# A change to a kernel

A Trainium2 kernel in Tile. Each change is traced through the code before it is run; then its result is given, and at the end why.

## The inputs

From the reference program:

~~~python
D_MODEL = 2048
BATCH = 1
SEQ = 256
DEPTH = 2
HEAD_DIM = 128
ATTN_WIDTH = D_MODEL // 2
N_Q_HEADS = ATTN_WIDTH // HEAD_DIM
N_KV_HEADS = max(1, N_Q_HEADS // 4)
GQA_GROUP = N_Q_HEADS // N_KV_HEADS
KV_WIDTH = N_KV_HEADS * HEAD_DIM
WINDOW = 128
BLOCK = 128
GMLP_WIDTH = D_MODEL - ATTN_WIDTH
GMLP_HEAD_DIM = 128
N_GMLP_HEADS = GMLP_WIDTH // GMLP_HEAD_DIM
CHUNK = 128
IN_WIDTH = ATTN_WIDTH + 2 * KV_WIDTH + 2 * GMLP_WIDTH
D_FF = 5632
CONV_WIDTH = 3
ROPE_THETA = 10000.0
EPS = 1e-6
MASK_VALUE = -1e30
DEPTH_2 = 1
CTX_LEN = 256
GRID_W = 64
N_MOD = 6
D_MIX = D_MODEL
HY_W = D_MIX // 2
HY_GROUPS = 8
HY_ORDER = 2
HY_PROJ = (HY_ORDER + 1) * HY_W
HY_CONV = 3
HY_POS_EMB = 33
HY_FILT_H = 64
HY_TARGET = 1e-2
HY_FAST = 0.3
HY_SLOW = 1.5
SSD_W = D_MIX - HY_W
SSD_HEADDIM = 64
SSD_HEADS = SSD_W // SSD_HEADDIM
SSD_GROUPS = 2
SSD_HPG = SSD_HEADS // SSD_GROUPS
SSD_STATE = 128
SSD_CONV = 3
SSD_CHUNK = 128
SSD_XBC = SSD_W + 2 * SSD_GROUPS * SSD_STATE
def setup_inputs(seed=0):
    out = dict(first_inputs(seed))
    for name, value in second_inputs(seed + 1).items():
        if name != "x":
            out[name + "_2"] = value
    return out
def setup_inputs(seed=0):
    import zlib
    import numpy as np
    out = dict(_drawn_inputs(seed))
    spreads = {}
    factors = {'norm1_g': 3.058,
     'q_norm_g': 8.0,
     'k_norm_g': 8.0,
     'sink': 8.0,
     'sgu_ln_g': 8.0,
     'sgu_ln_b': 8.0,
     'b_s': 7.067,
     'attn_out_g': 5.664,
     'sgu_out_g': 5.943,
     'norm2_g': 5.311,
     'conv_b': 8.0,
     'ctx_2': 6.403,
     'c_ctx_2': 8.0,
     'norm1_w_2': 11.172,
     'hy_conv_b_2': 37.171,
     'filt_freq_2': 2.672,
     'hy_norm_w_2': 56.856,
     'ssd_conv_b_2': 64.0,
     'ssd_d_2': 64.0,
     'ssd_norm_w_2': 56.0,
     'norm2_w_2': 11.215}
    for name, (base, spread) in spreads.items():
        noise = np.random.default_rng([zlib.crc32(name.encode()), seed]).standard_normal(out[name].shape)
        drawn = base * np.exp(spread * noise) if base else spread * noise
        out[name] = jnp.asarray(drawn.astype(out[name].dtype))
    for name, factor in factors.items():
        out[name] = (out[name] * factor).astype(out[name].dtype)
    return out
~~~

## The kernel

This version passes the check below. Parts that the changes do not touch are left out, as marked.

~~~python
import math
from contextlib import ExitStack
import numpy as np
import concourse.bass as bass
import concourse.tile as tile
from concourse import mybir
F32 = mybir.dt.float32
F32R = mybir.dt.float32r
ALU = mybir.AluOpType
AF = mybir.ActivationFunctionType
AX = mybir.AxisListType
PSUM = bass.MemoryType.PSUM
P = 128
T = 256
D = 2048
KT = D // P
NH = 8
FF_T = 44
EPS = 1e-6
UNIT = 16
HALF = 8
# ... lines 22 to 26 left out
LO_BUFS = 4
HI_AHEAD = 4
# ... lines 29 to 34 stand in the diff
LEAD_DOWN = 2
DOWN_MERGED = True
# ... lines 37 to 43 left out
def order_a(m_list, k_list):
    ks = [k for m in m_list for k in k_list]
    ms = [m for m in m_list for k in k_list]
    return ks, ms
# ... lines 48 to 55 left out
def block1_orders(l):
    allk = list(range(KT))
# ... lines 58 to 64 left out
    for a, b in FFN_PIECES:
        ms = [m for j in range(a, b) for m in (j, FF_T + j)]
        out.append(("w_up", l) + order_m(ms, allk, LEAD_UP if a == 0 else 0))
        out.append(("w_down", l) + order_m(list(range(16)), list(range(a, b)), LEAD_DOWN))
    return out
# ... lines 70 to 76 stand in the diff
    out.append(("w_out_2", 0) + order_a(list(range(WO_FIRST)), list(range(8, 16))))
    out.append(("w_out_2", 0) + order_a(list(range(WO_FIRST)), list(range(8))))
    out.append(("w_out_2", 0) + order_a(list(range(WO_FIRST, 16)), list(range(8, 16)) + list(range(8))))
# ... lines 80 to 108 left out
def host(inp):
# ... lines 110 to 156 left out
    fw3 = f["filt_w3_2"][0].reshape(64, 2, 2, 8, P).transpose(0, 3, 1, 2, 4)
# ... lines 158 to 166 left out
def constants():
# ... lines 168 to 175 left out
    i = np.arange(T)[:, None]
    j = np.arange(T)[None, :]
    m = np.where(np.abs(i - j) <= 128, 0.0, -1e30).astype(np.float32)
# ... lines 179 to 199 stand in the diff
    j2 = np.arange(T)[:, None]
    l2 = np.arange(T + 1)[None, :]
    tri = np.stack([j2 <= l2 - 1, j2 >= l2]).astype(np.float32)
    o["tri"] = np.ascontiguousarray(tri.reshape(2, 2, P, T + 1).transpose(2, 0, 1, 3))
    return o
def wait(n):
    for _ in range(n):
        yield
def late(n, g):
    yield from wait(n)
# ... lines 210 to 214 left out
class Stream:
# ... lines 216 to 218 left out
        self.raw = {}
# ... lines 220 to 224 left out
        self.cur_id = -1
        self.off = HALF
        self.halves = {}
        self.limit = 1 << 30
# ... lines 229 to 231 left out
            t = self.k.p_raw.tile([P, UNIT * P], F32, tag="raw", name="raw")
# ... lines 233 to 242 left out
    def emit_hi(self):
        u, half = divmod(self.hi_done, 2)
# ... lines 245 to 248 left out
        hi = self.k.p_hi.tile([P, HALF, P], F32R, tag="hi", name="hi")
        self.k.nc.scalar.copy(out=hi.rearrange("p a b -> p (a b)"), in_=sl)
# ... lines 251 to 253 left out
    def emit_lo(self):
        if self.lo_done >= 2 * self.units:
            return False
        u, half = divmod(self.lo_done, 2)
        hi, sl = self.his.pop(self.lo_done)
        lo = self.k.p_lo.tile([P, HALF, P], F32R, tag="lo", name="lo")
# ... lines 260 to 269 left out
    def prefetch(self, cur):
        while self.hi_done < min(cur + HI_AHEAD, self.limit):
            if not self.emit_hi():
                break
        while self.lo_done < min(cur + LO_AHEAD, self.limit, self.hi_done):
            if not self.emit_lo():
                break
# ... lines 277 to 281 left out
        self.off = 0
    def tile(self, n=1):
        if self.off == HALF:
            self.advance()
        if self.off % 4 == 0:
            self.k.tick()
        o = self.off
        self.off += n
        hi, lo = self.cur
        return (
            hi[:, o:o + n].rearrange("p a b -> p (a b)"),
            lo[:, o:o + n].rearrange("p a b -> p (a b)"),
        )
class Prog:
    def __init__(self, tc, i, o, ctx):
# ... lines 297 to 300 left out
        self.ctx = ctx
        self.gens = []
# ... lines 303 to 309 stand in the diff
        return g
    def tick(self):
        for g in list(self.gens):
            try:
                next(g)
            except StopIteration:
                self.gens.remove(g)
    def drain(self, g=None):
        n = 0
        while self.gens if g is None else g in self.gens:
            self.tick()
            n += 1
            assert n < 10000
    def until(self, *names):
        while not all(n in self.flags for n in names):
            yield
    def need(self, act, k):
        n = 0
        while k in act.pend:
# ... lines 329 to 331 left out
    def setup(self, units):
        self.p_const = self.pool("const")
        self.p_raw = self.pool("raw", bufs=RAW_BUFS)
        self.p_hi = self.pool("hi", bufs=HI_BUFS)
        self.p_lo = self.pool("lo", bufs=LO_BUFS)
        self.p_act = self.pool("act")
        self.p_mm = self.pool("mm", bufs=MM_BUFS, space=PSUM)
        self.p_aux = self.pool("aux", bufs=8 - MM_BUFS, space=PSUM)
        self.x = self.p_act.tile([P, KT, T], F32, name="x")
        self.u = [Act(self.p_act.tile([P, KT, 2, T], F32R, name=f"u{n}")) for n in range(2)]
        c = self.p_const
        self.pv = c.tile([P, PV["_n"]], F32, name="pv")
        self.ident = c.tile([P, P], F32, name="ident")
        self.ones = c.tile([P, P], F32, name="ones")
        self.eps = c.tile([P, 1], F32, name="eps")
        self.warm = c.tile([P, 1], F32, name="warm")
        self.acc = c.tile([P, T], F32, name="acc")
        self.vx = c.tile([P, T], F32, name="vx")
        self.rx = c.tile([P, T], F32, name="rx")
        self.vn = c.tile([P, 2], F32, name="vn")
        self.rn = c.tile([P, 2], F32, name="rn")
        self.mod = c.tile([P, 2, 96, 2], F32, name="mod")
        self.hdn = c.tile([64, T], F32, name="hdn")
        self.st = Stream(self, units)
    def col(self, name, j=0):
        o, n = PV[name]
        return self.pv[:, o + j:o + j + 1]
    def mmps(self):
        return self.p_mm.tile([P, 512], F32, tag="mm", name="mm")
    def aux(self):
        return self.p_aux.tile([P, 512], F32, tag="aux", name="aux")
    def mm3(self, d, hi, lo, act, k, first, last):
        nc = self.nc
        self.need(act, k)
        a = act.t[:, k]
        nc.tensor.matmul(d, lhsT=hi, rhs=a[:, 0], start=first, stop=False)
        nc.tensor.matmul(d, lhsT=hi, rhs=a[:, 1], start=False, stop=False)
        nc.tensor.matmul(d, lhsT=lo, rhs=a[:, 0], start=False, stop=last)
    def mm_a(self, ps, act, k, first, last, merged=False, dst=0):
        nc = self.nc
        hi, lo = self.st.tile()
# ... lines 373 to 377 left out
        nc.tensor.matmul(ps, lhsT=hi, rhs=a.rearrange("p a b -> p (a b)"), start=first, stop=False)
# ... lines 379 to 381 left out
        hi, lo = self.st.tile(n)
# ... lines 383 to 390 left out
    def gemm_a(self, act, ks=range(KT), merged=False):
        return self.gemm_m(1, act, ks, merged)[0]
# ... lines 393 to 399 left out
    def put_hi(self, act, k, src, scale=None):
# ... lines 401 to 406 left out
    def put_lo(self, act, k, src, scale=None):
# ... lines 408 to 420 left out
        s = pool.tile([P, T], F32, tag="sq", name="sq", bufs=2)
# ... lines 422 to 426 left out
    def norm(self, name, r, acc, n, v=None, nat=None):
        nc = self.nc
        self.flags.discard(name)
        ps = self.aux()
        nc.tensor.matmul(ps[:, :T], lhsT=self.ones, rhs=acc, start=True, stop=True)
        w = T
        if nat is not None:
            for h in range(2):
                nc.tensor.matmul(
                    ps[:, T + h:T + h + 1], lhsT=acc[:, h * P:(h + 1) * P], rhs=self.ones[:, 0:1], start=True, stop=True
                )
        yield
        nc.scalar.activation(out=r, in_=ps[:, :T], func=AF.Sqrt, scale=1.0 / n, bias=self.eps)
        if nat is not None:
            rn, vn = nat
            nc.scalar.activation(out=rn, in_=ps[:, T:T + 2], func=AF.Sqrt, scale=1.0 / n, bias=self.eps)
            nc.vector.tensor_scalar(
                out=vn, in0=ps[:, T:T + 2], scalar1=1.0 / n, scalar2=EPS, op0=ALU.mult, op1=ALU.add
            )
        if v is not None:
            nc.vector.tensor_scalar(out=v, in0=ps[:, :T], scalar1=1.0 / n, scalar2=EPS, op0=ALU.mult, op1=ALU.add)
        yield
        nc.vector.reciprocal(out=r, in_=r)
        if nat is not None:
            nc.vector.reciprocal(out=rn, in_=rn)
        self.flags.add(name)
# ... lines 453 to 471 left out
        self.st.limit = 1
        self.add(self.first_norm())
    def first_norm(self):
# ... lines 475 to 483 left out
        self.st.limit = 1 << 30
# ... lines 485 to 494 left out
        yield from wait(2)
        yield from self.norm("nx", self.rx, self.acc, D, v=self.vx, nat=(self.rn, self.vn))
    def mixer(self, l, ps0):
        nc = self.nc
        u0, u1 = self.u
        with ExitStack() as ctx:
# ... lines 501 to 517 left out
            def qk(ps, h, is_q):
# ... lines 519 to 523 left out
                yield from wait(2)
# ... lines 525 to 536 left out
                yield from wait(2)
# ... lines 538 to 553 left out
                yield from wait(2)
# ... lines 555 to 565 left out
            def quad(g, b):
# ... lines 567 to 589 left out
                yield from wait(2)
# ... lines 591 to 595 left out
                yield from wait(2)
# ... lines 597 to 602 left out
                yield from wait(2)
# ... lines 604 to 611 left out
                yield from wait(2)
# ... lines 613 to 644 left out
            def attention():
# ... lines 646 to 648 left out
                yield from wait(2)
# ... lines 650 to 660 left out
                yield from wait(2)
# ... lines 662 to 676 left out
            def gv_ev(pss, n):
# ... lines 678 to 695 left out
                yield from wait(2)
# ... lines 697 to 706 left out
            def gu_ev(ps, h):
# ... lines 708 to 713 left out
                yield from wait(2)
                nc.scalar.activation(out=s, in_=s, func=AF.Gelu_apprx_tanh)
                while fl("ln") not in self.flags:
                    yield
                    if fl("ln") in self.flags:
                        yield from wait(2)
# ... lines 720 to 732 left out
                yield from wait(2)
# ... lines 734 to 739 left out
                if h == NH - 1:
                    yield from wait(2)
                    yield from self.norm(fl("rs"), accs, accs, NH * P)
            u1.pend = set(range(KT))
            def consts():
                if l == 0:
                    yield from wait(5)
# ... lines 747 to 754 left out
                yield from wait(6 if l == 0 else 2)
# ... lines 756 to 784 left out
            def wo_ev(ps, m):
# ... lines 786 to 791 left out
                yield from wait(2)
# ... lines 793 to 812 left out
            self.drain()
            return pss
    def ffn(self, l, next_gain, ps0):
        nc = self.nc
        u0, u1 = self.u
        with ExitStack() as ctx:
            p = self.pool(f"ffn{l}", ctx=ctx)
            self.add(self.ada(p, l))
            def up_ev(ps, c, res, j):
# ... lines 822 to 825 left out
                yield from wait(2)
# ... lines 827 to 839 left out
                if len(res) == 1:
                    yield from wait(2)
# ... lines 842 to 847 left out
                yield from wait(2)
# ... lines 849 to 851 left out
            def down_ev(ps, m, last):
# ... lines 853 to 858 left out
                yield from wait(2)
# ... lines 860 to 895 left out
            self.drain()
            return pss
    def ada(self, p, l):
# ... lines 899 to 916 left out
        yield from wait(8)
# ... lines 918 to 953 left out
    def ctx_stats(self, p):
# ... lines 955 to 968 left out
        yield from wait(2)
        yield from self.norm("nc", self.accc, self.accc, D)
    def ctx_norm(self, p):
        nc = self.nc
        u0 = self.u[0]
# ... lines 974 to 976 left out
        for q in range(4):
# ... lines 978 to 981 left out
            for k in range(4):
                t = p.tile([P, T], F32, tag="ct", name="ct", bufs=2)
                nc.vector.tensor_tensor(out=t, in0=cx[:, k], in1=self.accc, op=ALU.mult)
                yield from wait(2)
# ... lines 986 to 992 left out
    def filter_mlp(self, p):
        nc = self.nc
        fw = p.tile([64, 131], F32, name="fw")
        ft = p.tile([33, T], F32, name="ft")
        nc.sync.dma_start(out=fw, in_=self.i["fw12"])
        nc.sync.dma_start(out=ft, in_=self.i["feats"])
        yield from wait(16)
        src = ft
        for n in range(2):
# ... lines 1002 to 1020 left out
            dst = y if n == 0 else self.hdn
# ... lines 1022 to 1024 left out
            yield from wait(2)
    def conv(self, ps, c, pre, a, rows):
# ... lines 1027 to 1037 left out
        )
        nc.vector.scalar_tensor_tensor(
# ... lines 1040 to 1056 stand in the diff
                        out=t, in0=t, scalar1=g[:, k:k + 1], scalar2=sh[:, k:k + 1], op0=ALU.mult, op1=ALU.add
                    )
                ts[k] = t
            if 1 <= k <= KT:
# ... lines 1061 to 1072 stand in the diff
            with ExitStack() as ctx2:
                pp = self.pool("hy", ctx=ctx2)
                self.hyena(pp, g1, held)
    def ssd(self, pp, g1):
        nc = self.nc
        u0, u1 = self.u
        st_ = self.st
        xs = pp.tile([P, 8, T], F32, name="xs")
        cT = pp.tile([P, 2, T], F32, name="cT")
        bT = pp.tile([P, 2, T], F32, name="bT")
# ... lines 1083 to 1089 stand in the diff
            gl = pc.tile([P, KT], F32, name="gl")
            shl = pc.tile([P, KT], F32, name="shl")
# ... lines 1092 to 1106 stand in the diff
            xcn = pc.tile([P, 2, 8 * P], F32, name="xcn")
            dt4 = pc.tile([P, 4, 32], F32, name="dt4")
            dta = pc.tile([P, 4, 32], F32, name="dta")
            wct = pc.tile([P, 2, 32], F32, name="wct")
            def lat_ev(ps, m):
                if m < 8:
                    dst = xs[:, m]
                elif m < 10:
                    dst = bT[:, m - 8]
                else:
                    dst = cT[:, m - 10]
                yield from self.conv(ps[:, :T], m, "ssd", dst, 4)
                yield
                nc.scalar.activation(out=dst, in_=dst, func=AF.Silu)
                self.flags.add(f"lat{m}")
            def ctx_ev(ps, m):
                a = pc.tile([P, T], F32, tag="ca", name="ca", bufs=2)
# ... lines 1124 to 1130 stand in the diff
                yield
                dst = xcn[:, :, m * P:(m + 1) * P] if m < 8 else bcn[:, :, m - 8]
                nc.scalar.copy(out=dst, in_=q[:, :T].rearrange("p (a b) -> p a b", a=2))
                self.flags.add(f"ctx{m}")
            def dt_gen():
# ... lines 1136 to 1139 left out
                nc.vector.tensor_tensor(out=wdl, in0=wd, in1=wdh.bitcast(F32), op=ALU.subtract)
                yield
# ... lines 1142 to 1156 stand in the diff
                    out=pre, in0=q[:, :P].rearrange("p (a b) -> p a b", a=4),
                    in1=dtv[:, 0:32].unsqueeze(1).to_broadcast([P, 4, 32]), op=ALU.add,
# ... lines 1159 to 1204 left out
                nc.vector.tensor_tensor(out=wct, in0=wct, in1=dt4[:, 2:4], op=ALU.mult)
                b = self.aux()
# ... lines 1207 to 1213 stand in the diff
                for d in range(2):
                    pss = [self.mmps(), self.mmps()]
                    for s in range(2):
                        xw = pc.tile([P, 16, 64], F32, tag="xw", name="xw", bufs=1)
                        nc.vector.tensor_tensor(
# ... lines 1219 to 1225 stand in the diff
                                start=s == 0, stop=s == 1,
                            )
# ... lines 1228 to 1253 stand in the diff
                    self.mm3(pl[:, T:], hi, lo, u0, k, k == 0, False)
                    self.mm3(pl[:, :T], hi, lo, u1, k, False, k == KT - 1)
# ... lines 1256 to 1262 left out
            self.drain()
        with ExitStack() as ctx3:
            pc = self.pool("lat", ctx=ctx3)
# ... lines 1266 to 1268 left out
            def prep():
# ... lines 1270 to 1275 left out
                for g in range(2):
                    for s in range(2):
# ... lines 1278 to 1284 left out
                        for d, o0, o1, l0, l1, sh in parts:
                            nc.vector.tensor_tensor(
                                out=gm[:, g, d, o0:o1], in0=a[:, l0:l1], in1=tri[:, d, s, l0 + sh:l1 + sh], op=ALU.mult
                            )
# ... lines 1289 to 1300 stand in the diff
                    .unsqueeze(3).to_broadcast([32, 2, 2, 64]),
                )
                parts = ((0, 0, 0, T, 0), (0, 1, P, T, T), (1, 0, 0, P, 0), (1, 1, 0, T, P))
                def bc(hh):
                    h = 2 * j + hh
# ... lines 1306 to 1323 stand in the diff
                    h = 2 * j + hh
                    for d, s, l0, l1, off in parts:
# ... lines 1326 to 1337 left out
                a0 = bc(0)
                yield
# ... lines 1340 to 1364 stand in the diff
                nc.vector.tensor_tensor(out=ef[:, :T], in0=ef[:, :T], in1=ef[:, T:], op=ALU.add)
                nc.vector.scalar_tensor_tensor(
# ... lines 1367 to 1373 stand in the diff
                z = pc.tile([P, T], F32, tag="z", name="z", bufs=2)
                nc.scalar.activation(out=z, in_=ps[:, :T], func=AF.Silu)
# ... lines 1376 to 1382 left out
                if j % 4 == 3:
# ... lines 1384 to 1386 left out
                    for i in range(4 * g, 4 * g + 4):
# ... lines 1388 to 1392 left out
                        self.put_hi(u0, 8 + i, y)
                        yield
# ... lines 1395 to 1464 stand in the diff
            yield from self.conv(ps[:, :T], i * 8 + c, "hy", a, 4)
# ... lines 1466 to 1520 stand in the diff
            yield
# ... lines 1522 to 1528 stand in the diff
                ps = held.pop(0) if held else self.gemm_a(u1, merged=True)
                self.add(convs(ps, c, i, cres[c]))
                if i == 0 and c + 1 < 8:
                    self.tick()
# ... lines 1533 to 1539 stand in the diff
                    prev = cur if c >= 1 else None
                    cur = self.add(hy(c, fres[c], cres[c]))
# ... lines 1542 to 1553 left out
        for m in range(nf):
            for k in range(8, 16):
                hi, lo = self.st.tile()
                self.mm3(pss[m], hi, lo, u0, k, k == 8 and m % 2 == 0, False)
        for m in range(nf):
            for k in range(8):
                hi, lo = self.st.tile()
# ... lines 1561 to 1569 left out
        self.drain()
    def mlp(self):
        nc = self.nc
        u0, u1 = self.u
        with ExitStack() as ctx:
            p = self.pool("mlp", ctx=ctx)
            g2 = p.tile([P, KT], F32, name="g2")
            gl = p.tile([P, KT], F32, name="gl2")
            shl = p.tile([P, KT], F32, name="shl2")
# ... lines 1579 to 1585 stand in the diff
                s = p.tile([P, T], F32, tag="s", name="s", bufs=4)
                nc.scalar.copy(out=c1, in_=ps[:, T:])
# ... lines 1588 to 1590 left out
                yield from wait(2)
# ... lines 1592 to 1594 left out
            def down_ev(ps, m, last):
# ... lines 1596 to 1600 left out
                if last:
                    yield from wait(2 if m < 15 else 0)
# ... lines 1603 to 1619 left out
            self.drain()
# ... lines 1621 to 1629 left out
def program(tc, i, o, stop=None):
# ... lines 1631 to 1637 stand in the diff
                ps = k.mixer(l, ps)
# ... lines 1639 to 1659 left out
~~~

## The check

Each version is built for the chip and then run in the instruction-level simulator with its race detector on. The run must end, and the outputs must be finite and agree with the reference within bounds. A version can fail by a data race, a semaphore race, a deadlock, NaN or inf, wrong values, a read of memory that it has not written, or a refusal by the build. The simulator fills memory that was never written with NaN and refuses most reads of bytes that still belong to an earlier tile. Tile gives a tile its slot at its first write; tiles of one tag take their slots in the order in which the code first writes them, while other ready work may be reordered; a deadlock over slots is found when the kernel is built. The race detector takes semaphore waits and drains, with what follows from them, as order. Queue order serves between TensorE's matmuls and transposes, except in the row-tile case below; on another engine it does not order a compute instruction's write after an earlier compute instruction's read, whatever the distance. It also counts as data races, when nothing orders them, two engines on one PSUM bank and 32-partition quadrant, reads included; two matmuls from different row tiles of one tiling mode into one bank and quadrant; and two Pool instructions in which different Q7 cores both read or both write the same 16 partitions, the cores being counted from each operand's start partition. A wait on an engine's compute instruction covers its earlier compute instructions. Most reads of SBUF or PSUM bytes last written under another tensor's name are refused, padding included.

## Change 1, to the kernel above

~~~diff
--- before.py
+++ after.py
@@ -29,6 +29,14 @@
 LO_AHEAD = 3
 MM_BUFS = 5
 WO_FIRST = 8
+HY_0 = 7
+FILT_W = 3
+FILT_1 = 10
+ST_W = 3
+CTX_W = 5
+CTX_FIRST = 4
+UNITS = 542 + CTX_FIRST
+HY = (2, 0, 4, 1, 2)
 LEAD_IN = (4, 2)
 LEAD_O = 3
 LEAD_UP = 2
@@ -70,7 +78,8 @@
 def block2_orders():
     allk = list(range(KT))
     out = []
-    out.append(("w_in_2", 0) + order_a([32, 33] + list(range(24, 32)) + [34, 35], allk))
+    first = [32, 33] + list(range(24, 24 + CTX_FIRST))
+    out.append(("w_in_2", 0) + order_a(first + first + list(range(24 + CTX_FIRST, 32)) + [34, 35], allk))
     out.append(("w_zg", 0) + order_a(list(range(8)), allk))
     hy = [m for c in range(8) for m in (c, 8 + c, 16 + c)]
     out.append(("w_in_2", 0) + order_a(hy, allk))
@@ -179,21 +188,22 @@
     o["mask"] = np.ascontiguousarray(m.reshape(2, P, T).transpose(1, 0, 2))
     o["ident"] = np.eye(P, dtype=np.float32)
     L = T
-    w = 2 * np.pi * (np.arange(L) + 0.5) / (2 * L)
+    w = 2 * np.pi * (np.arange(P) + 0.5) / (2 * L)
     ph = np.arange(L)[:, None] * w[None, :]
     cs = np.concatenate([np.cos(ph), np.sin(ph)], 1)
-    o["dft"] = np.ascontiguousarray(cs.reshape(2, P, 512).transpose(1, 0, 2)).astype(np.float32)
-    ics = np.concatenate([np.cos(ph).T, np.sin(ph).T], 0) / L
-    o["idft"] = np.ascontiguousarray(ics.reshape(4, P, L).transpose(1, 0, 2)).astype(np.float32)
+    o["dft"] = np.ascontiguousarray(cs.reshape(P, 2, 2 * P)).astype(np.float32)
+    ics = np.stack([np.cos(ph).T, np.sin(ph).T], 1) / L
+    o["idft"] = np.ascontiguousarray(ics.reshape(P, 2, P, 2).transpose(0, 3, 1, 2)).astype(np.float32)
+    par = np.concatenate([np.arange(0, L, 2), np.arange(1, L, 2)])
     t = np.linspace(0.0, 1.0, L, dtype=np.float32)[:, None]
     ww = np.float32(2.0 * math.pi) * np.arange(L, dtype=np.float32)[:, None] / np.float32(L)
     fr = np.linspace(1e-4, 15, 16, dtype=np.float32)[None, :]
     a = (fr * ww).astype(np.float32).astype(np.float64)
     feats = np.concatenate([t, np.cos(a), -np.sin(a)], 1).astype(np.float32)
-    o["feats"] = np.ascontiguousarray(feats.T)
+    o["feats"] = np.ascontiguousarray(feats.T[:, par])
     dl = np.linspace(math.log(1e-2) / 1.5, math.log(1e-2) / 0.3, 1024, dtype=np.float32)
     win = np.exp((-t * np.abs(dl)).astype(np.float32).astype(np.float64)).astype(np.float32)
-    win = win.reshape(2, P, 8, P).transpose(1, 2, 0, 3)
+    win = win[par].reshape(2, P, 8, P).transpose(1, 2, 0, 3)
     wz = win.copy()
     wz[0, :, 0] = 0.0
     o["win"] = np.ascontiguousarray(np.stack([win, wz], 3))
@@ -303,7 +313,7 @@
         self.flags = set()
         self.rate = 0.0
     def pool(self, name, bufs=1, space=None, ctx=None):
-        kw = {"space": space} if space is not None else {}
+        kw = {"space": space} if space is not None else {"reuse_waits": "tile"}
         return (ctx or self.ctx).enter_context(self.tc.tile_pool(name=name, bufs=bufs, **kw))
     def add(self, g):
         self.gens.append(g)
@@ -1040,17 +1050,20 @@
             out=av[:, :, 0:w - 1], in0=pv[:, :, 1:w], scalar=self.col(f"{pre}_w2", c), in1=av[:, :, 0:w - 1],
             op0=ALU.mult, op1=ALU.add,
         )
-    def norm_all(self, p, act, g, sh, burst, per):
+    def norm_all(self, p, act, g, sh, burst):
         nc = self.nc
         act.pend = set(range(KT))
+        if not burst:
+            yield from wait(3)
         for _ in self.norm("nx", self.rx, self.acc, D):
-            pass
+            if not burst:
+                yield
         ts = {}
         for k in range(KT + 2):
             if k < KT:
                 t = p.tile([P, T], F32, tag="t2", name="t2", bufs=4)
                 nc.vector.tensor_tensor(out=t, in0=self.x[:, k], in1=self.rx, op=ALU.mult)
-                if k % 3 != 2:
+                if k % 3 != 2 or not burst:
                     nc.scalar.activation(out=t, in_=t, func=AF.Identity, scale=g[:, k:k + 1], bias=sh[:, k:k + 1])
                 else:
                     nc.vector.tensor_scalar(
@@ -1061,12 +1074,13 @@
                 self.put_hi(act, k - 1, ts[k - 1])
             if k >= 2:
                 self.put_lo(act, k - 2, ts.pop(k - 2))
-            if k >= burst and (k - burst) % per == 0:
+            if k >= burst:
                 yield
     def block2(self):
         with ExitStack() as ctx:
             p = self.pool("b2", ctx=ctx)
             g1 = p.tile([P, KT], F32, name="g1")
+            self.dft = p.tile([P, 2, 2 * P], F32, name="dft")
             with ExitStack() as ctx2:
                 pp = self.pool("ssd", ctx=ctx2)
                 held = self.ssd(pp, g1)
@@ -1083,7 +1097,8 @@
         st = pp.tile([P, 2, 2, 512], F32, name="st")
         dtl = pp.tile([P, 2, 32], F32, name="dtl")
         acs = pp.tile([P, 2, 32], F32, name="acs")
-        acT = pp.tile([32, T], F32, name="acT")
+        acT = pp.tile([32, 2, T], F32R, name="acT")
+        eye = pp.tile([32, 32], F32R, name="eye")
         tri = pp.tile([P, 2, 2, T + 1], F32, name="tri")
         with ExitStack() as ctx3:
             pc = self.pool("ctx", ctx=ctx3)
@@ -1092,15 +1107,13 @@
             self.gain(0, 1, "norm1_w", gl)
             self.modulation(0, 0, shl)
             self.modulation(0, 2, g1)
-            st_.limit = st_.cur_id + 1 + 4
-            st_.prefetch(st_.cur_id + 1)
-            self.add(self.norm_all(pc, u1, gl, shl, 3, 2))
-            self.tick()
+            self.add(self.norm_all(pc, u1, gl, shl, 0))
             wd = pc.tile([P, KT, 32], F32, tag="xw", name="wd", bufs=1)
             dtv = pc.tile([P, 64], F32, name="dtv")
             nc.scalar.dma_start(out=wd, in_=self.i["wdt"])
             nc.scalar.dma_start(out=dtv, in_=self.i["dtv"])
             nc.scalar.dma_start(out=tri, in_=self.i["tri"])
+            nc.scalar.dma_start(out=self.dft, in_=self.i["dft"])
             wdh = pc.tile([P, KT, 32], F32R, name="wdh")
             wdl = pc.tile([P, KT, 32], F32R, name="wdl")
             bcn = pc.tile([P, 2, 2, P], F32, name="bcn")
@@ -1124,7 +1137,7 @@
                 yield from self.conv(ps[:, :T], m, "ssd", a, 1)
                 yield
                 nc.scalar.activation(out=a, in_=a, func=AF.Silu)
-                yield from wait(2)
+                yield from wait(CTX_W)
                 q = self.aux()
                 for b in range(2):
                     nc.tensor.transpose(q[:, b * P:(b + 1) * P], a[:, b * P:(b + 1) * P], self.ident)
@@ -1142,15 +1155,17 @@
                 yield
                 q = self.aux()
                 for n, act in ((0, u1), (1, u0)):
-                    for b in range(2):
-                        d = q[:, (2 * n + b) * 32:(2 * n + b + 1) * 32]
-                        for k in range(KT):
-                            ah = act.t[:, k, 0, b * P:(b + 1) * P]
-                            al = act.t[:, k, 1, b * P:(b + 1) * P]
-                            nc.tensor.matmul(d, lhsT=ah, rhs=wdh[:, k], start=k == 0, stop=False)
-                            nc.tensor.matmul(d, lhsT=ah, rhs=wdl[:, k], start=False, stop=False)
-                            nc.tensor.matmul(d, lhsT=al, rhs=wdh[:, k], start=False, stop=k == KT - 1)
-                        yield
+                    for k in range(KT):
+                        self.mm3(q[:32, n * T:(n + 1) * T], wdh[:, k], wdl[:, k], act, k, k == 0, k == KT - 1)
+                        if k % 8 == 7:
+                            yield
+                dtr = pc.tile([32, 4 * P], F32, tag="xw", name="dtr", bufs=1)
+                nc.scalar.copy(out=dtr, in_=q[:32])
+                yield from wait(2)
+                q = self.aux()
+                for n in range(4):
+                    nc.tensor.transpose(q[:, n * 32:(n + 1) * 32], dtr[:, n * P:(n + 1) * P], self.ident[:32, :32])
+                yield
                 sp = lambda nm: pc.tile([P, 4, 32], F32, tag=nm, name=nm, bufs=1)
                 pre, e, w, z = sp("pre"), sp("e"), sp("w"), sp("z")
                 nc.vector.tensor_tensor(
@@ -1207,7 +1222,10 @@
                 for lt in range(2):
                     nc.tensor.transpose(b[:32, lt * P:(lt + 1) * P], acs[:, lt], self.ident)
                 yield
-                nc.vector.tensor_copy(out=acT, in_=b[:32, :T])
+                nc.scalar.copy(out=acT[:, 0], in_=b[:32, :T])
+                nc.scalar.copy(out=eye, in_=self.ident[:32, :32])
+                yield
+                nc.vector.tensor_tensor(out=acT[:, 1], in0=b[:32, :T], in1=acT[:, 0].bitcast(F32), op=ALU.subtract)
                 self.flags.add("dt")
             def states():
                 yield from self.until("dt", *[f"ctx{m}" for m in range(10)])
@@ -1219,7 +1237,7 @@
                             out=xw, in0=xcn[:, s].rearrange("p (h d) -> p h d", h=16),
                             in1=wct[:, s, d * 16:d * 16 + 16].unsqueeze(2).to_broadcast([P, 16, 64]), op=ALU.mult,
                         )
-                        yield from wait(2)
+                        yield from wait(ST_W)
                         for g in range(2):
                             nc.tensor.matmul(
                                 pss[g], lhsT=bcn[:, s, g], rhs=xw[:, 8 * g:8 * g + 8].rearrange("p a b -> p (a b)"),
@@ -1228,26 +1246,14 @@
                         yield
                     for g in range(2):
                         nc.scalar.copy(out=st[:, d, g], in_=pss[g])
-            views = []
-            for m in (8, 9):
-                ps = self.mmps()
-                for k in range(KT):
-                    hi, lo = st_.tile()
-                    views.append((hi, lo))
-                    self.mm3(ps[:, :T], hi, lo, u0, k, k == 0, k == KT - 1)
-                self.add(ctx_ev(ps, m))
-            for j, m in enumerate((8, 9)):
-                ps = self.mmps()
-                for k in range(KT):
-                    hi, lo = views[j * KT + k]
-                    self.mm3(ps[:, :T], hi, lo, u1, k, k == 0, k == KT - 1)
-                    if k % 4 == 3:
-                        self.tick()
-                self.add(lat_ev(ps, m))
-            views = None
-            st_.limit = 1 << 30
-            self.add(dt_gen())
-            for m in range(8):
+            first = [8, 9] + list(range(CTX_FIRST))
+            for m in first:
+                self.add(ctx_ev(self.gemm_a(u0, merged=True), m))
+            for n, m in enumerate(first):
+                self.add(lat_ev(self.gemm_a(u1, merged=True), m))
+                if n == 0:
+                    self.add(dt_gen())
+            for m in range(CTX_FIRST, 8):
                 pl = self.mmps()
                 for k in range(KT):
                     hi, lo = st_.tile()
@@ -1289,12 +1295,11 @@
                     for s in range(2):
                         yield from trans(s, g)
                     self.flags.add(f"prep{g}")
-            def pair(j):
+            def pair(j, bank):
                 g = j // 4
-                yield from self.until(f"prep{g}")
-                py = self.mmps()
-                po = self.mmps()
-                sel = pc.tile([32, 2, P], F32, tag="sel", name="sel", bufs=1)
+                yield from self.until(f"prep{g}", *([f"half{j - 1}"] if j else []))
+                py = bank[:, T:]
+                sel = pc.tile([32, 2, P], F32R, tag="sel", name="sel", bufs=1)
                 nc.vector.tensor_copy(
                     out=sel.rearrange("p d (h m) -> p d h m", h=2),
                     in_=self.ident[:32, 0:32].rearrange("p (d h) -> p d h", d=2)[:, :, 2 * j:2 * j + 2]
@@ -1306,18 +1311,19 @@
                     a = self.aux()
                     for d in range(2):
                         r = d * 16 + h
-                        nc.tensor.matmul(
-                            a[:, d * T:(d + 1) * T], lhsT=self.ident[:32, r:r + 1].to_broadcast([32, P]), rhs=acT,
-                            start=True, stop=True,
-                        )
+                        for n in range(2):
+                            nc.tensor.matmul(
+                                a[:, d * T:(d + 1) * T], lhsT=eye[:, r:r + 1].to_broadcast([32, P]), rhs=acT[:, n],
+                                start=n == 0, stop=n == 1,
+                            )
                     return a
                 def diff(hh, a):
                     h = 2 * j + hh
                     e = pc.tile([P, 2, 384], F32, tag="e", name="e", bufs=2)
                     for d, s, l0, l1, off in parts:
-                        nc.vector.tensor_scalar(
-                            out=e[:, d, off:off + l1 - l0], in0=a[:, d * T + l0:d * T + l1],
-                            scalar1=acs[:, s, d * 16 + h:d * 16 + h + 1], scalar2=0.0, op0=ALU.subtract, op1=ALU.min,
+                        nc.scalar.activation(
+                            out=e[:, d, off:off + l1 - l0], in_=a[:, d * T + l0:d * T + l1], func=AF.Relu,
+                            scale=-1.0, bias=acs[:, s, d * 16 + h:d * 16 + h + 1],
                         )
                     return e
                 def weigh(hh, e):
@@ -1340,25 +1346,31 @@
                 e0 = diff(0, a0)
                 a1 = bc(1)
                 yield
-                nc.scalar.activation(out=e0, in_=e0, func=AF.Exp)
+                nc.scalar.activation(out=e0, in_=e0, func=AF.Exp, scale=-1.0)
                 e1 = diff(1, a1)
+                po = self.mmps()
                 for d in range(2):
                     nc.tensor.matmul(
                         po[:, d * T:(d + 1) * T], lhsT=st[:, d, g, (j % 4) * P:(j % 4 + 1) * P], rhs=cT[:, g],
                         start=True, stop=True,
                     )
                 yield
-                nc.scalar.activation(out=e1, in_=e1, func=AF.Exp)
+                nc.scalar.activation(out=e1, in_=e1, func=AF.Exp, scale=-1.0)
                 weigh(0, e0)
                 a = self.aux()
                 for d in range(2):
-                    nc.tensor.matmul(a[:, d * T:(d + 1) * T], lhsT=sel[:, d], rhs=acT, start=True, stop=True)
-                yield
+                    for n in range(2):
+                        nc.tensor.matmul(
+                            a[:, d * T:(d + 1) * T], lhsT=sel[:, d], rhs=acT[:, n], start=n == 0, stop=n == 1
+                        )
+                yield
+                self.flags.add(f"half{j}")
                 weigh(1, e1)
                 ef = pc.tile([P, 512], F32, tag="ef", name="ef", bufs=1)
                 nc.scalar.activation(out=ef, in_=a, func=AF.Exp)
+                yield
                 mix(0, e0)
-                yield from wait(2)
+                yield
                 mix(1, e1)
                 x = xs[:, j]
                 nc.vector.tensor_tensor(out=ef, in0=po, in1=ef, op=ALU.mult)
@@ -1367,7 +1379,7 @@
                     out=x, in0=x, scalar=self.col("ssd_d", j), in1=ef[:, :T], op0=ALU.mult, op1=ALU.add
                 )
                 yield
-                nc.vector.tensor_tensor(out=x, in0=py[:, :T], in1=x, op=ALU.add)
+                nc.vector.tensor_tensor(out=x, in0=py, in1=x, op=ALU.add)
                 self.flags.add(f"pair{j}")
             def zg_ev(ps, j):
                 g = j // 4
@@ -1395,70 +1407,75 @@
                         self.put_lo(u0, 8 + i, y)
             u0.pend = set(range(KT))
             self.add(prep())
-            prev = None
             for j in range(8):
-                if prev is not None:
-                    self.drain(prev)
-                prev = self.add(pair(j))
                 ps = zps if j == 0 else self.gemm_a(u1, merged=True)
+                while j >= 2 and f"pair{j - 2}" not in self.flags:
+                    self.tick()
+                self.add(pair(j, ps))
                 self.add(zg_ev(ps, j))
             held = [self.gemm_a(u1, merged=True) for _ in range(2)]
             self.drain()
         return held
+    def filt(self, pp, c, res):
+        nc = self.nc
+        dft = self.dft
+        f3 = pp.tile([64, 512], F32, tag="f3", name="f3", bufs=1)
+        wn = pp.tile([P, 2, 2 * P], F32, tag="wn", name="wn", bufs=1)
+        nc.sync.dma_start(out=f3, in_=self.i["fw3"][:, c])
+        nc.sync.dma_start(out=wn, in_=self.i["win"][:, c].rearrange("p t d c -> p t (d c)"))
+        yield from wait(FILT_1 if c == 0 else 4)
+        hw = pp.tile([P, 2, 2, 2, P], F32, tag="hw", name="hw", bufs=1)
+        pm = pp.tile([P, 2, 2, 2, P], F32, tag="pm", name="pm", bufs=1)
+        kf = pp.tile([P, 2, 2, 2, P], F32, tag="kf", name="kf", bufs=3)
+        rn = pp.tile([P, 2], F32, tag="rn", name="rn", bufs=3)
+        for t in range(2):
+            a = self.aux()
+            nc.tensor.matmul(a, lhsT=self.hdn[:, t * P:(t + 1) * P], rhs=f3, start=True, stop=True)
+            yield
+            nc.vector.tensor_tensor(
+                out=hw[:, t].rearrange("p o d c -> p o (d c)"), in0=a.rearrange("p (o x) -> p o x", o=2),
+                in1=wn[:, t].unsqueeze(1).to_broadcast([P, 2, 2 * P]), op=ALU.mult,
+            )
+        nc.vector.tensor_tensor(out=pm[:, 0], in0=hw[:, :, :, 0], in1=hw[:, :, :, 1], op=ALU.add)
+        nc.vector.tensor_tensor(out=pm[:, 1], in0=hw[:, :, :, 0], in1=hw[:, :, :, 1], op=ALU.subtract)
+        yield
+        nc.scalar.activation(
+            out=hw.rearrange("p t o d c -> p (t o d c)"), in_=hw.rearrange("p t o d c -> p (t o d c)"), func=AF.Abs
+        )
+        yield from wait(FILT_W)
+        a = self.aux()
+        for o in range(2):
+            for n in range(4):
+                nc.tensor.matmul(
+                    a[:, o:o + 1], lhsT=hw[:, n // 2, o, n % 2], rhs=self.ones[:, 0:1], start=n == 0, stop=n == 3
+                )
+        yield
+        nc.vector.tensor_scalar(out=rn, in0=a[:, 0:2], scalar1=EPS, scalar2=None, op0=ALU.add)
+        nc.vector.reciprocal(out=rn, in_=rn)
+        for cs in range(2):
+            a = self.aux()
+            for t in range(2):
+                nc.tensor.matmul(
+                    a[:, t * T:(t + 1) * T], lhsT=dft[:, t, cs * P:(cs + 1) * P],
+                    rhs=pm[:, cs, t].rearrange("p o c -> p (o c)"), start=True, stop=True,
+                )
+            yield
+            ke = pp.tile([P, T], F32, tag="ke", name="ke", bufs=1)
+            nc.scalar.copy(out=ke, in_=a[:, :T])
+            yield
+            for half, op in ((0, ALU.add), (1, ALU.subtract)):
+                nc.vector.tensor_tensor(
+                    out=kf[:, cs, half].rearrange("p o c -> p (o c)"), in0=ke, in1=a[:, T:], op=op
+                )
+        res.append(kf)
+        res.append(rn)
+        self.flags.add(f"filt{c}")
     def hyena(self, pp, g1, held):
         nc = self.nc
         u0, u1 = self.u
-        dft = pp.tile([P, 2, 512], F32, name="dft")
-        idft = pp.tile([P, 4, T], F32, name="idft")
-        nc.scalar.dma_start(out=dft, in_=self.i["dft"])
+        dft = self.dft
+        idft = pp.tile([P, 2, 2, P], F32, name="idft")
         nc.scalar.dma_start(out=idft, in_=self.i["idft"])
-        def filt(c, res):
-            f3 = pp.tile([64, 512], F32, tag="f3", name="f3", bufs=1)
-            wn = pp.tile([P, 2, 2 * P], F32, tag="wn", name="wn", bufs=1)
-            nc.sync.dma_start(out=f3, in_=self.i["fw3"][:, c])
-            nc.sync.dma_start(out=wn, in_=self.i["win"][:, c].rearrange("p t d c -> p t (d c)"))
-            yield from wait(10 if c == 0 else 4)
-            hw = pp.tile([P, 2, 2, 2, P], F32, tag="hw", name="hw", bufs=1)
-            pm = pp.tile([P, 2, 2, 2, P], F32, tag="pm", name="pm", bufs=1)
-            kf = pp.tile([P, 2, 2, 2, P], F32, tag="kf", name="kf", bufs=3)
-            rn = pp.tile([P, 2], F32, tag="rn", name="rn", bufs=3)
-            for t in range(2):
-                a = self.aux()
-                nc.tensor.matmul(a, lhsT=self.hdn[:, t * P:(t + 1) * P], rhs=f3, start=True, stop=True)
-                yield
-                nc.vector.tensor_tensor(
-                    out=hw[:, t].rearrange("p o d c -> p o (d c)"), in0=a.rearrange("p (o x) -> p o x", o=2),
-                    in1=wn[:, t].unsqueeze(1).to_broadcast([P, 2, 2 * P]), op=ALU.mult,
-                )
-            nc.vector.tensor_tensor(out=pm[:, 0], in0=hw[:, :, :, 0], in1=hw[:, :, :, 1], op=ALU.add)
-            nc.vector.tensor_tensor(out=pm[:, 1], in0=hw[:, :, :, 0], in1=hw[:, :, :, 1], op=ALU.subtract)
-            yield
-            nc.scalar.activation(
-                out=hw.rearrange("p t o d c -> p (t o d c)"), in_=hw.rearrange("p t o d c -> p (t o d c)"), func=AF.Abs
-            )
-            yield from wait(2)
-            a = self.aux()
-            for o in range(2):
-                for n in range(4):
-                    nc.tensor.matmul(
-                        a[:, o:o + 1], lhsT=hw[:, n // 2, o, n % 2], rhs=self.ones[:, 0:1], start=n == 0, stop=n == 3
-                    )
-            yield
-            nc.vector.tensor_scalar(out=rn, in0=a[:, 0:2], scalar1=EPS, scalar2=None, op0=ALU.add)
-            nc.vector.reciprocal(out=rn, in_=rn)
-            for cs in range(2):
-                a = self.aux()
-                for ft in range(2):
-                    for t in range(2):
-                        nc.tensor.matmul(
-                            a[:, ft * T:(ft + 1) * T], lhsT=dft[:, t, cs * T + ft * P:cs * T + ft * P + P],
-                            rhs=pm[:, cs, t].rearrange("p o c -> p (o c)"), start=t == 0, stop=t == 1,
-                        )
-                yield
-                nc.scalar.copy(out=kf[:, cs].rearrange("p f o c -> p (f o c)"), in_=a)
-            res.append(kf)
-            res.append(rn)
-            self.flags.add(f"filt{c}")
         def convs(ps, c, i, res):
             a = pp.tile([P, T], F32, tag="hc", name="hc", bufs=7)
             res.append(a)
@@ -1466,55 +1483,85 @@
             self.flags.add(f"hc{c}.{i}")
         def hy(c, fres, cres):
             yield from self.until(f"filt{c}", f"hc{c}.0")
-            yield
+            yield from wait(HY[4] + (HY_0 if c == 0 else 0))
             kf, rn = fres
             z = cres[0]
             for o in range(2):
                 a = self.aux()
+                zp = z.rearrange("p (n t) -> p t n", t=2)
                 for t in range(2):
-                    nc.tensor.transpose(a[:, t * P:(t + 1) * P], z[:, t * P:(t + 1) * P], self.ident)
+                    nc.tensor.transpose(a[:, t * P:(t + 1) * P], zp[:, t], self.ident)
                 zb = pp.tile([P, T], F32, tag="zb", name="zb", bufs=2)
                 nc.scalar.activation(out=zb, in_=z, func=AF.Copy, scale=self.col(f"hy_bias{o}", c))
                 yield
                 zn = pp.tile([P, 2, P], F32, tag="zn", name="zn", bufs=2)
                 nc.scalar.copy(out=zn.rearrange("p a b -> p (a b)"), in_=a[:, :T])
-                yield from wait(2)
+                yield from wait(HY[0])
                 pz = self.mmps()
-                for q in range(4):
-                    for t in range(2):
+                for t in range(2):
+                    for cs in range(2):
+                        q = 2 * t + cs
                         nc.tensor.matmul(
-                            pz[:, q * P:(q + 1) * P], lhsT=dft[:, t, q * P:(q + 1) * P], rhs=zn[:, t], start=t == 0, stop=t == 1
+                            pz[:, q * P:(q + 1) * P], lhsT=dft[:, t, cs * P:(cs + 1) * P], rhs=zn[:, t], start=True, stop=True
                         )
                 yield
+                ze = pp.tile([P, 2, P], F32, tag="ze", name="ze", bufs=1)
+                nc.scalar.copy(out=ze.rearrange("p a b -> p (a b)"), in_=pz[:, :T])
+                yield from wait(HY[1])
                 ta = pp.tile([P, 2, 2, P], F32, tag="ta", name="ta", bufs=1)
                 tb = pp.tile([P, 2, 2, P], F32, tag="tb", name="tb", bufs=1)
-                pz4 = pz.rearrange("p (a b c) -> p a b c", a=2, b=2)
+                y = pp.tile([P, 2, 2, P], F32, tag="y", name="y", bufs=1)
+                zo = pz[:, T:].rearrange("p (a b) -> p a b", a=2)
+                for half, op in ((0, ALU.add), (1, ALU.subtract)):
+                    nc.vector.tensor_tensor(out=y[:, :, half], in0=ze, in1=zo, op=op)
                 for cs, dst in ((0, ta), (1, tb)):
-                    for a2 in range(2):
-                        nc.vector.tensor_tensor(out=dst[:, a2], in0=pz4[:, a2], in1=kf[:, cs, :, o], op=ALU.mult)
-                y = pp.tile([P, 4, P], F32, tag="y", name="y", bufs=1)
-                nc.vector.tensor_tensor(out=y[:, 0:2], in0=ta[:, 0], in1=tb[:, 1], op=ALU.subtract)
-                nc.vector.tensor_tensor(out=y[:, 2:4], in0=tb[:, 0], in1=ta[:, 1], op=ALU.add)
-                yield from wait(2)
+                    nc.vector.tensor_tensor(
+                        out=dst, in0=y, in1=kf[:, cs, :, o].unsqueeze(1).to_broadcast([P, 2, 2, P]), op=ALU.mult
+                    )
+                nc.vector.tensor_tensor(out=ta[:, 0], in0=ta[:, 0], in1=tb[:, 1], op=ALU.subtract)
+                nc.vector.tensor_tensor(out=ta[:, 1], in0=tb[:, 0], in1=ta[:, 1], op=ALU.add)
+                for t, op in ((0, ALU.add), (1, ALU.subtract)):
+                    nc.vector.tensor_tensor(out=y[:, t], in0=ta[:, :, 0], in1=ta[:, :, 1], op=op)
+                yield from wait(HY[2])
                 a = self.aux()
-                for q in range(4):
-                    nc.tensor.matmul(a[:, :T], lhsT=y[:, q], rhs=idft[:, q], start=q == 0, stop=q == 3)
+                for t in range(2):
+                    for cs in range(2):
+                        nc.tensor.matmul(
+                            a[:, t * P:(t + 1) * P], lhsT=y[:, t, cs], rhs=idft[:, t, cs], start=cs == 0, stop=cs == 1
+                        )
                 yield
                 yield from self.until(f"hc{c}.{o + 1}")
                 s = cres[o + 1]
+                zv = zb.rearrange("p (n t) -> p t n", t=2)
                 nc.vector.scalar_tensor_tensor(
-                    out=zb, in0=a[:, :T], scalar=rn[:, o:o + 1], in1=zb, op0=ALU.mult, op1=ALU.add
+                    out=zv, in0=a[:, :T].rearrange("p (t n) -> p t n", t=2), scalar=rn[:, o:o + 1], in1=zv,
+                    op0=ALU.mult, op1=ALU.add,
                 )
                 nc.vector.tensor_tensor(out=s, in0=zb, in1=s, op=ALU.mult)
                 z = s
-                yield
+                yield from wait(HY[3])
             sq = pp.tile([P, T], F32, tag="hq", name="hq", bufs=1)
             nc.scalar.activation(out=sq, in_=z, func=AF.Square)
             yield from wait(2)
-            yield from self.norm(f"hn{c}", sq, sq, P)
+            a = self.aux()
+            for h in range(2):
+                nc.tensor.matmul(
+                    a[:, h:h + 1], lhsT=sq[:, h * P:(h + 1) * P], rhs=self.ones[:, 0:1], start=True, stop=True
+                )
+            yield
+            hr = pp.tile([P, 2], F32, tag="hr", name="hr", bufs=2)
+            nc.scalar.activation(out=hr, in_=a[:, 0:2], func=AF.Sqrt, scale=1.0 / P, bias=self.eps)
+            yield
+            nc.vector.reciprocal(out=hr, in_=hr)
+            yield from wait(2)
+            a = self.aux()
+            for h in range(2):
+                nc.tensor.matmul(
+                    a[:, h * P:(h + 1) * P], lhsT=hr[:, h:h + 1].to_broadcast([P, P]), rhs=self.ident, start=True, stop=True
+                )
             yield
             nc.vector.scalar_tensor_tensor(
-                out=z, in0=z, scalar=self.col("hy_norm", c), in1=sq, op0=ALU.mult, op1=ALU.mult
+                out=z, in0=z, scalar=self.col("hy_norm", c), in1=a[:, :T], op0=ALU.mult, op1=ALU.mult
             )
             yield
             self.put_hi(u0, c, z)
@@ -1522,7 +1569,7 @@
             self.put_lo(u0, c, z)
         fres = {c: [] for c in range(8)}
         cres = {c: [] for c in range(8)}
-        self.add(filt(0, fres[0]))
+        self.add(self.filt(pp, 0, fres[0]))
         prev = None
         for c in range(8):
             for i in range(3):
@@ -1533,7 +1580,7 @@
                     if f"filt{c}" not in self.flags:
                         while f"filt{c}" not in self.flags:
                             self.tick()
-                    self.add(filt(c + 1, fres[c + 1]))
+                    self.add(self.filt(pp, c + 1, fres[c + 1]))
                 if i == 0:
                     if prev is not None and c >= 2:
                         self.drain(prev)
@@ -1579,7 +1626,7 @@
             self.gain(0, 4, "norm2_w", gl)
             self.modulation(0, 3, shl)
             self.modulation(0, 5, g2)
-            self.add(self.norm_all(p, u1, gl, shl, 4, 1))
+            self.add(self.norm_all(p, u1, gl, shl, 4))
             self.tick()
             def up_ev(ps, j):
                 c1 = p.tile([P, T], F32, tag="c1", name="c1", bufs=2)
@@ -1631,7 +1678,7 @@
     with ExitStack() as ctx:
         k = Prog(tc, i, o, ctx)
         with tc.manual_schedule():
-            k.setup({"l0": 177}.get(stop, 540))
+            k.setup({"l0": 178}.get(stop, UNITS))
             k.load_x()
             ps = None
             for l in range(2):
~~~

### Trace

1. The diff in order.
- Constants: `HY_0`, `FILT_W`, `FILT_1`, `ST_W`, `CTX_W`, `CTX_FIRST`, `UNITS = 546`, `HY`.
- `block2_orders`: the first six weight rows are streamed twice.
- `constants`: half-length `dft`/`idft`, `feats` and `win` in even/odd order.
- `pool`: SBUF pools get `reuse_waits`.
- `norm_all`: spread over ticks when `burst` is 0.
- `block2`/`ssd`: `self.dft` in pool `b2`; `acT` as an F32R hi/lo pair; `eye`.
- `ctx_ev`, `dt_gen`, `states`: new waits, and dt computed transposed through `dtr` (tag `xw`).
- Gemm loops without `views`.
- `pair`: `py` is the upper half of the z bank; Relu/Exp signs; `half{j}` flags; two pairs at once.
- `filt` becomes a method; `hy` uses an even/odd transform and a new norm; `mlp` call; `program` unit counts.

2. Weight stream. Is the unit count consistent? The old order read rows 32 and 33 once and kept `views`. The new one reads [32,33,24..27] twice, which is 6 extra rows of 16 tiles. `UNIT = 16`, so 540 + 6 = 546 = 542 + 4. Consumption is six `gemm_a(u0)`, six `gemm_a(u1)`, then rows 28..31 from `range(CTX_FIRST, 8)`, then 34 and 35 in left-out lines. The orders agree.

3. `norm_all` with `burst` 0. `act.pend = set(range(KT))` now runs only at the first tick, since `self.tick()` is gone. Can `u1` be read before that? Six `u0` gemms of 16 tiles tick 24 times first, so pending is set at the first tick, and `need` ticks until each `k` leaves it. `dt_gen` calls `mm3`, hence `need`, inside a generator; re-entry would be an error. It is added after a whole `u1` gemm, so nothing is pending in either operand.

4. dt. `q[:32, n*T:(n+1)*T]` gets two complete groups of M = 32, in one bank one after another. The second start clears written bits, not data, as the Trainium skill's PSUM page states. `dtr` copies all 512 columns. Four transposes take [32,128] to [128,32] with `self.ident[:32, :32]`; blocks 0,1 are `u1` and 2,3 are `u0`, the old order (2n+b). Tag `xw`, one buffer: `wd` is last read for `wdh`/`wdl` before `dtr` is written, and `dtr` is read by the transposes before `xw` of `states`, which waits for "dt". Closed.

5. `acT`. `acT[:, 0]` is the rounded copy and `acT[:, 1]` the remainder from `b[:32, :T]`; both precede the flag "dt". `eye` and `sel` hold 0 and 1, exact under F32R. Each broadcast is two matmuls, n = 0 start and n = 1 stop. Scalar and vector reads of `b` are ordered by Tile's bank tracking.

6. Decay. The old value was exp(min(a − acs, 0)). The new one is Relu(−a + acs), then Exp with scale −1: the same. The four `parts` fill 0..256, 256..384 for d = 0 and 0..128, 128..384 for d = 1, so `e` is fully written.

7. `py = bank[:, T:]`. Does the z gemm use those columns? `zg_ev` reads only `ps[:, :T]` for z with the merged gemm, so the upper half is free once the gemm ends. A start of `mix` clears bits of the finished z group, leaving its data. Scalar's z read against TensorE's writes in one bank is serialized by Tile. The lines of `mix` itself are left out; its indices 0..T fit 256 columns.

8. `mm` slots, five. Pair stages by tick: 1 `bc(0)`, 2 `diff`, 3 `po`, 4 `sel` matmuls, 5 `half`, 6 `mix(0)`, 7 `mix(1)`, 8 flag. With pair 0 starting at S, pair j starts at S+4j. When `po` 2 appears at S+10, live are `ps` 1, `po` 1, `ps` 2, `po` 2, `ps` 3: five, because pair 0 ended at S+7. At the end, `held[1]` is written after pair 6 has ended; live are `ps` 7, `po` 7 and two held. It fits. `sel` (one buffer): last read at tick 4, rewritten at the next pair's tick 1, which is tick 5. `e` (two): `mix(0)` at tick 6 precedes the next `e0` in the same tick, and `mix(1)` the next `e1`. `ef`: ticks 5 to 7, next at 9.

9. Transform algebra. Frequency L−1−k has angle π − θ, so cosine sums become E − O and sine sums O − E. The code uses E − O for both, in `kf` and in `y`, so half 1 carries the negated sine. The real product is unchanged and the imaginary one negated. On the inverse the sign (−1)^n remains, so even n takes half0 + half1 and odd n half0 − half1, as in `for t, op in ((0, ALU.add), (1, ALU.subtract))`. `dft` row p, parity t is time 2p+t; `feats`, `win` and `zp` give the same order; `wz[0, :, 0]` is still time 0. `idft[f, t, cs, n]` matches, and `zv` writes back interleaved.

10. Layouts in `hy`. `pz` block q = 2t+cs gives `ze` and `zo` as [cs, channel]. `ta` = y·kc and `tb` = y·ks; `ta[:, 0]` is made from `tb[:, 1]`, then `ta[:, 1]` is rewritten from itself and `tb[:, 0]`. `y` is rewritten after both products. Each vector instruction has at most one PSUM input. New norm: column sums, square root, reciprocal, then broadcast `hr` times identity gives hr[n] in every row. Correct.

11. `y` has one buffer and two `hy` may run. Can windows overlap? Within a loop pass `y` is written at stage 4 and read by TensorE at stage 8; the next at 14 and 18. Counting from hy(0)'s addition, hy(0)'s base is tick 10. filt(1) ends at tick 16, so hy(1)'s base is 19. hy(1) writes `y` at 23 and reads it at 27; hy(0) wants its second `y` at 24. VectorE must therefore wait for TensorE's work of tick 27. Does that work need VectorE after 24? Its `y` is from tick 23; filt(2)'s sums use `hw` written at 23 and Abs on ScalarE; the aux banks in use were emptied before; lo tiles are fetched `LO_AHEAD = 3` halves ahead, while three ticks use about two. It appears as a stall rather than a cycle, but the engine of `emit_lo` is left out.

12. `ca` (two buffers) is held for about seven ticks with `CTX_W = 5`, and a third `ctx_ev` comes eight ticks later. `kf` of one `filt` is complete before its flag. `self.dft` is loaded in `ssd`, under the same tile, before any read.

13. Weighing. Algebra, layouts and bank sharing close. The riskiest new access is the second `y` under the wait of `HY[2]` = 4, closed by the data for hy(1)'s matmul being issued earlier at tick 23; a slot deadlock is the residual danger. A pass is forecast.

Verdict before the run: it passes the check (chance of passing: 71 in 100).

### Result

The version passed the check.

## Why change 1 passed

A near version deadlocked:

~~~text
DeadlockException: Deadlock detected!
Tile sel_26036 (needed by I-26037, InstTensorCopy from kernel.py::1303) is waiting for a slot of tag 'sel' (without tag= or offset=, a tile's tag is its name) of pool 'lat' (bufs=1); all of that tag's slots are held by sel_26029.
Tile raw_26097 (needed by I-26098, InstDMACopy from kernel.py::248) is waiting for a slot of tag 'raw' (without tag= or offset=, a tile's tag is its name) of pool 'raw' (bufs=3); all of that tag's slots are held by raw_25817, raw_25890, raw_25982.
[cut]
~~~

From that version to this one (the hunks that bear on the fault; 10 others are left out):

~~~diff
--- before.py
+++ after.py
@@ -1298,5 +1298,5 @@
             def pair(j, bank):
                 g = j // 4
-                yield from self.until(f"prep{g}")
+                yield from self.until(f"prep{g}", *([f"half{j - 1}"] if j else []))
                 py = bank[:, T:]
                 sel = pc.tile([32, 2, P], F32R, tag="sel", name="sel", bufs=1)
@@ -1365,4 +1365,5 @@
                         )
                 yield
+                self.flags.add(f"half{j}")
                 weigh(1, e1)
                 ef = pc.tile([P, 512], F32, tag="ef", name="ef", bufs=1)
~~~

The tightest place is tag `sel`, `bufs=1`, now that `self.drain(prev)` is gone and two pairs may be open. A pair writes `sel` at its tick 1; the last printed read is `lhsT=sel[:, d]` at tick 4. The new wait `*([f"half{j - 1}"] if j else [])` holds the next pair until `self.flags.add(f"half{j}")` at tick 5, so every printed reader is issued before the next `sel` write.

The near version waited only for `prep{g}`. Two pairs of one group, both parked there, start in one tick. The ids fit: after `sel_26029` come its copy, the `bc(0)` bank and four matmuls, then `sel_26036`, exactly seven numbers on. The second `tensor_copy`, I-26037, therefore asks for the only slot before the first pair's `sel` matmuls are issued.

That copy has to wait, and if VectorE keeps program order, as `tc.manual_schedule()` suggests, its later work waits behind it. Likely the matmuls that would free the slot then wait on later VectorE work, such as the stream's lo halves; the message shows `raw` stuck too, but `emit_lo`'s engine is not printed and the rest is cut. The rule, that a tile waits until a slot of its tag is free, comes from the message. The near version differs elsewhere too; those edits were not run separately. The kernel before the change was protected by `self.drain(prev)`.

On a chip. No chip run of this version is shown, and a pass in the simulator leaves that open.

The trace in hindsight. The forecast was right. Step 8 decided it: it has `sel` last read at tick 4 and rewritten at tick 5, and its recounts of `e`, `ef` and the five `mm` banks hold. But "pair j starts at S+4j" is assumed there. Only the `half` wait enforces the four-tick spacing when two pairs are released by one `prep` flag, and the step lists `half` as a stage without saying what it prevents. Step 13 ranked `y` as the riskiest access instead; the result settles that `y`, also one buffer, closes no slot cycle at build. Step 11 rested on the left-out engine of `emit_lo`; steps 3 and 7 on unseen `need` and `mix`.

To carry over. When a drain between generators is removed, check each one-buffer tag for two generators released by the same flag in one tick, and find the line that issues the first one's last read before the second one's first write.
